# A change to a kernel

A Trainium2 kernel in Tile. Each change is traced through the code before it is run; then its result is given, and at the end why.

## The inputs

From the reference program:

~~~python
D_MODEL = 1024
BATCH = 1
SEQ = 1024
DEPTH = 1
MIX_WIDTH = D_MODEL
SGU_GROUPS = 4
SGU_CH = D_MODEL // 8
SGU_WIDTH = SGU_GROUPS * SGU_CH
CHUNK = 128
DIFF_HEADS = 4
DIFF_QK_DIM = D_MODEL // 16
DIFF_V_DIM = 2 * DIFF_QK_DIM
DIFF_QK_WIDTH = DIFF_HEADS * 2 * DIFF_QK_DIM
DIFF_WIDTH = DIFF_HEADS * DIFF_V_DIM
Q_BLOCK = 128
IN_WIDTH = 2 * SGU_WIDTH + 2 * DIFF_QK_WIDTH + DIFF_WIDTH
MEM_LEN = 256
MEM_HEADS = 4
MEM_HEAD_DIM = D_MODEL // MEM_HEADS
MEM_WIDTH = MEM_HEADS * MEM_HEAD_DIM
N_GROUPS = 4
EXPERTS_PER_GROUP = 8
N_EXPERTS = N_GROUPS * EXPERTS_PER_GROUP
TOP_K = 2
D_EXPERT = D_MODEL // 2
EXPERT_BLOCK = 128
RMS_EPS = 1e-6
LN_EPS = 1e-5
kernel_name = "hymba_sgu_diffattn_alibi_memxattn_hmoe"
_drawn_inputs = setup_inputs
def setup_inputs(seed: int = 0) -> dict:
    key = jax.random.key(seed)
    ks = jax.random.split(key, 32)
    L, D = DEPTH, D_MODEL
    f32 = jnp.float32
    def nrm(k, shape, scale):
        return jax.random.normal(k, shape, f32) * scale
    def gain(k, shape):
        return 1.0 + 0.05 * jax.random.normal(k, shape, f32)
    return {
        "x": jax.random.normal(ks[0], (BATCH, SEQ, D), f32),
        "mem": jax.random.normal(ks[1], (BATCH, MEM_LEN, D), f32),
        "norm_mix": gain(ks[2], (L, D)),
        "w_in": nrm(ks[3], (L, D, IN_WIDTH), D ** -0.5),
        "sgu_ln_g": gain(ks[4], (L, SGU_GROUPS, SGU_CH)),
        "sgu_ln_b": nrm(ks[5], (L, SGU_GROUPS, SGU_CH), 0.02),
        "sgu_w": nrm(ks[6], (L, SGU_GROUPS, CHUNK, CHUNK), CHUNK ** -0.5),
        "sgu_b": gain(ks[7], (L, SGU_GROUPS, CHUNK)),
        "lambda_q1": nrm(ks[8], (L, DIFF_QK_DIM), 0.1),
        "lambda_k1": nrm(ks[9], (L, DIFF_QK_DIM), 0.1),
        "lambda_q2": nrm(ks[10], (L, DIFF_QK_DIM), 0.1),
        "lambda_k2": nrm(ks[11], (L, DIFF_QK_DIM), 0.1),
        "diff_subln": gain(ks[12], (L, DIFF_V_DIM)),
        "w_out": nrm(ks[13], (L, MIX_WIDTH, D), MIX_WIDTH ** -0.5),
        "norm_xq": gain(ks[14], (L, D)),
        "norm_mem": gain(ks[15], (L, D)),
        "w_q_mem": nrm(ks[16], (L, D, MEM_WIDTH), D ** -0.5),
        "w_kv_mem": nrm(ks[17], (L, D, 2 * MEM_WIDTH), D ** -0.5),
        "w_o_mem": nrm(ks[18], (L, MEM_WIDTH, D), MEM_WIDTH ** -0.5),
        "norm_ffn": gain(ks[19], (L, D)),
        "w_router_group": nrm(ks[20], (L, D, N_GROUPS), D ** -0.5),
        "b_router_group": nrm(ks[21], (L, N_GROUPS), 0.01),
        "w_router_expert": nrm(ks[22], (L, D, N_EXPERTS), D ** -0.5),
        "b_router_expert": nrm(ks[23], (L, N_EXPERTS), 0.01),
        "w_gate": nrm(ks[24], (L, N_EXPERTS, D, D_EXPERT), D ** -0.5),
        "w_up": nrm(ks[25], (L, N_EXPERTS, D, D_EXPERT), D ** -0.5),
        "w_down": nrm(ks[26], (L, N_EXPERTS, D_EXPERT, D), D_EXPERT ** -0.5),
        "norm_final": gain(ks[27], (D,)),
    }
def setup_inputs(seed=0):
    import zlib
    import numpy as np
    out = dict(_drawn_inputs(seed))
    spreads = {}
    factors = {'sgu_ln_b': 5.135,
     'lambda_k1': 6.537,
     'lambda_q2': 6.65,
     'norm_xq': 4.556,
     'norm_mem': 4.337,
     'b_router_group': 64.0,
     'b_router_expert': 44.244,
     'norm_ffn': 4.809}
    for name, (base, spread) in spreads.items():
        noise = np.random.default_rng([zlib.crc32(name.encode()), seed]).standard_normal(out[name].shape)
        drawn = base * np.exp(spread * noise) if base else spread * noise
        out[name] = __import__('jax').numpy.asarray(drawn.astype(out[name].dtype))
    for name, factor in factors.items():
        out[name] = (out[name] * factor).astype(out[name].dtype)
    return out
~~~

## The kernel

This version passes the check below. Parts that the changes do not touch are left out, as marked.

~~~python
import math
from contextlib import ExitStack
import concourse.bass as bass
import concourse.tile as tile
from concourse import mybir
from concourse.masks import make_identity
F32 = mybir.dt.float32
F32R = mybir.dt.float32r
I32 = mybir.dt.int32
AF = mybir.ActivationFunctionType
OP = mybir.AluOpType
AX = mybir.AxisListType
PSUM = bass.MemoryType.PSUM
DRAM = bass.MemoryType.DRAM
S = 1024
D = 1024
KT = 8
H = 512
NE = 32
# ... lines 20 to 26 stand in the diff
    def run(self, *gens):
        live = [[g, 0.0] for g in gens]
        while live:
# ... lines 30 to 50 left out
                live.remove(pick)
def tile_layer(tc, a, out):
    nc = tc.nc
# ... lines 54 to 59 stand in the diff
    mm = nc.tensor.matmul
    tt = nc.vector.tensor_tensor
    red = nc.vector.tensor_reduce
    def unit(name, shape, dt=F32):
        return up.tile(shape, dt, name=name, tag="u", bufs=NU)
    def half(name, shape=(128, H), dt=F32):
        return up.tile(list(shape), dt, name=name, tag="v", bufs=NV)
    def ps1(name="ps"):
        return psum.tile([128, 512], F32, name=name, tag="ps", bufs=4)
    def ps2(name="pd"):
        return psum.tile([128, 1024], F32, name=name, tag="pd", bufs=2)
    def mm3(o, sh, sl, mh, ml, start, stop):
        mm(o, sh, mh, start=start, stop=False)
        mm(o, sh, ml, start=False, stop=False)
        mm(o, sl, mh, start=False, stop=stop)
    def split(hi, lo, src):
        nc.scalar.copy(hi, src)
        nc.vector.tensor_sub(lo, src, hi.bitcast(F32))
# ... lines 78 to 96 stand in the diff
    make_identity(nc, ident)
    ones = cp.tile([128, 128], F32, name="ones")
    nc.vector.memset(ones, 1.0)
    def col(name, n=KT):
        t = cp.tile([128, n], F32, name="c_" + name)
        nc.sync.dma_start(t, a[name])
        return t
    def row(t, ap, n):
# ... lines 105 to 111 stand in the diff
    plan = []
    def add_cols(w, c0):
        plan.append((w[:, c0:c0 + 128], 8))
# ... lines 115 to 135 stand in the diff
        add_cols(a["w_q_mem"], f * 128)
# ... lines 137 to 143 stand in the diff
            for w in (wg, wu):
                for q in range(4):
                    plan.append((w[e, q * 256:(q + 1) * 256, :], 2))
        if e > 0:
            for k in range(4):
                plan.append((wd[e - 1, k * 128:(k + 1) * 128, :], 1))
    raws, parts = {}, {}
    ptr = {"load": 0, "split": 0, "use": 0}
    ahead = {"load": 3, "split": 1}
    def pump():
        while ptr["load"] < min(len(plan), ptr["use"] + ahead["load"]):
            j = ptr["load"]
            src, k = plan[j]
            raw = unit("raw", [128, 1024])
            nc.sync.dma_start(raw.rearrange("p (k c) -> p k c", k=k), src.rearrange("(k p) c -> p k c", p=128))
            raws[j] = raw
            ptr["load"] += 1
        while ptr["split"] < min(ptr["load"], ptr["use"] + ahead["split"]):
            j = ptr["split"]
            raw = raws.pop(j)
            hi = unit("whi", [128, 1024], F32R)
            lo = unit("wlo", [128, 1024], F32R)
            split(hi, lo, raw)
            parts[j] = (hi, lo)
            ptr["split"] += 1
    def take():
        j = ptr["use"]
        ptr["use"] += 1
# ... lines 172 to 227 stand in the diff
            yield 1.3, 0.0
# ... lines 229 to 236 stand in the diff
                wh, wl = take()
                for t in range(2):
# ... lines 239 to 289 stand in the diff
            p = ps1("pp")
            hs = slice(h * H, (h + 1) * H)
            for k in range(KT):
                mm3(p, wh[:, k], wl[:, k], hTh[k][:, hs], hTl[k][:, hs], k == 0, k == KT - 1)
                if k % 2 and k < 7:
                    yield 1.28, 0.0
            evac(h, p)
            yield 1.28, 0.0
    def proj_p(evac):
        w = [take() for _ in range(2)]
        for t2 in range(4):
            p = ps1("pp")
            for j in range(2):
                ts = slice((2 * t2 + j) * 128, (2 * t2 + j + 1) * 128)
                for k in range(KT):
                    wh, wl = w[k // 4]
                    mm3(p[:, j * 256:(j + 1) * 256], hTh[k][:, ts], hTl[k][:, ts], wh[:, k % 4], wl[:, k % 4],
                        k == 0, k == KT - 1)
                    if k == 3:
                        yield 1.3, 0.0
# ... lines 310 to 316 stand in the diff
    def attn_consts():
        for i, n in enumerate(("lambda_q1", "lambda_k1", "lambda_q2", "lambda_k2")):
            row(lam4[:, i], a[n], 64)
        nc.sync.dma_start(subg, a["diff_subln"])
        for i in range(2):
            nc.vector.scalar_tensor_tensor(lam4[:, 2 * i], lam4[:, 2 * i], 1.0, lam4[:, 2 * i + 1], op0=OP.mult,
                                           op1=OP.mult, accum_out=lam[:, i:i + 1])
        nc.scalar.activation(lam[:, 2:4], lam[:, 0:2], AF.Exp)
        nc.vector.scalar_tensor_tensor(lam[:, 0:1], lam[:, 2:3], 0.8 - 0.6 * math.exp(-0.0), lam[:, 3:4],
# ... lines 326 to 338 stand in the diff
            if t2 % 2 == 0:
# ... lines 340 to 350 stand in the diff
        bias = unit("bias", [128, S])
        nc.gpsimd.iota(bias, pattern=[[-1, S]], base=896, channel_multiplier=1, allow_small_or_imprecise_dtypes=True)
        nc.gpsimd.tensor_scalar(bias, bias, -slope, 0.0, op0=OP.mult, op1=OP.add)
        nc.gpsimd.affine_select(bias, bias, pattern=[[-1, S]], compare_op=OP.is_ge, fill=NEG, base=896,
                                channel_multiplier=1)
        ot = unit("ot", [128, S])
        A, ready = {}, {}
        def score(i):
# ... lines 359 to 361 left out
            pr = []
            for m in range(2):
# ... lines 364 to 369 left out
                nc.vector.tensor_tensor_reduce(out=pe[:, :nk], in0=s[:, :nk], in1=bias[:, 896 - q0:1024],
                                               scale=1.0, scalar=NEG, op0=OP.add, op1=OP.max,
# ... lines 372 to 378 left out
            nc.vector.reciprocal(stt[:, 6:8], stt[:, 4:6])
            tt(stt[:, 7:8], stt[:, 7:8], lam[:, 0:1], op=OP.mult)
            nc.gpsimd.tensor_scalar(pr[1][:, :nk], pr[1][:, :nk], stt[:, 7:8], 0.0, op0=OP.mult, op1=OP.add)
            nc.vector.scalar_tensor_tensor(pr[0][:, :nk], pr[0][:, :nk], stt[:, 6:7], pr[1][:, :nk],
                                           op0=OP.mult, op1=OP.subtract)
            A[i] = pr[0]
            merge.t += 0
            ready[i] = merge.t + 0.00125 * nk + 2.5 + 0.006 * nk
            yield 0.00125 * nk + 0.1, 0.3 + 0.001 * nk
# ... lines 388 to 393 stand in the diff
            for b2 in range(0, nkb, 2):
                pt = ps1("pt")
                last = b2 == nkb - 2
# ... lines 397 to 419 left out
            nc.scalar.copy(ot[:, g * 256:(g + 1) * 256], po[:, :256])
        order = [score(0), score(1), score(2), av(0), score(3), score(4), av(1), score(5), score(6), av(2), score(7),
                 av(3)]
        for s in order:
            for x in s:
                yield x
        if hd % 2:
# ... lines 427 to 441 stand in the diff
        w = unit("sgw", [128, 2, 4, 128])
        nc.sync.dma_start(w[:, 0], a["sgu_wT"].rearrange("g s t -> s g t"))
        nc.gpsimd.affine_select(w[:, 0], w[:, 0], pattern=[[0, 4], [1, 128]], compare_op=OP.is_ge, fill=0.0, base=0,
                                channel_multiplier=-1)
        lg = sm.tile([128, 8], F32, name="lngb")
        nc.sync.dma_start(lg[:, 0:4], a["sgu_ln_g"])
        nc.sync.dma_start(lg[:, 4:8], a["sgu_ln_b"])
        row(w[:, 1].rearrange("p g t -> p (g t)"), a["sgu_b"], 512)
        sg["w"], sg["g"] = w, lg
    def sgu_bias():
# ... lines 452 to 454 left out
        for g in range(4):
            nc.vector.scalar_tensor_tensor(w[:, 1, g], pb[:, g * 128:(g + 1) * 128], lg[:, 4 + g:5 + g], w[:, 1, g],
                                           op0=OP.mult, op1=OP.add)
    def sgu(pr):
        w, lg = sg["w"], sg["g"]
        v = []
        bs = sm.tile([128, 8, 2, 6], F32, name="bs")
        mv = sm.tile([128, 8, 2, 2], F32, name="mv")
        rs = sm.tile([128, 8, 2], F32, name="rs")
        def evac(t2, p):
# ... lines 465 to 472 stand in the diff
                    nc.vector.bn_aggr(mv[:, 2 * t2 + t, g], bs[:, 2 * t2 + t, g])
        for x in proj_p(evac):
# ... lines 475 to 484 stand in the diff
                        nc.vector.tensor_scalar(x, x, mv[:, t, g2, 0:1], rs[:, t, g2:g2 + 1], op0=OP.subtract,
# ... lines 486 to 492 stand in the diff
                    mm(p[:, t * 128:(t + 1) * 128], v[h][:, t, g], w[:, 0, gg], start=True, stop=True)
                sp = half("sp", (128, 4, 128))
                nc.vector.scalar_tensor_tensor(sp, p.rearrange("p (t c) -> p t c", t=4), lg[:, gg:gg + 1],
# ... lines 496 to 554 stand in the diff
            q = unit("qmh", [128, 2, H], F32R), unit("qml", [128, 2, H], F32R)
            for d in range(2):
                wh, wl = w[d]
                p = ps1("pp")
                for k in range(KT):
# ... lines 560 to 573 stand in the diff
        kk = unit("kmhl", [128, 2, 2, 256], F32R)
        split(kk[:, 0], kk[:, 1], kr)
        vr = half("kr", (128, 2, 256))
        nc.sync.dma_start(vr, vmd[:, :, hd * 256:(hd + 1) * 256])
# ... lines 578 to 587 stand in the diff
                ts = slice(t * 128, (t + 1) * 128)
                for d in range(2):
                    mm3(s[:, t * 256:(t + 1) * 256], qh[:, d, ts], ql[:, d, ts], kk[:, 0, d], kk[:, 1, d],
                        d == 0, d == 1)
                if t == 1:
                    yield 1.3, 0.0
            mx = sm.tile([128, 12], F32, name="mx", bufs=2)
            s3 = s.rearrange("p (t k) -> p t k", t=4)
            red(mx[:, 0:4], s3, axis=AX.X, op=OP.max, negate=True)
            pe = unit("pe", [128, 4, 256])
            for t in range(4):
                nc.scalar.activation(pe[:, t], s3[:, t], AF.Exp, bias=mx[:, t:t + 1], accum_out=mx[:, 4 + t:5 + t])
            nc.vector.reciprocal(mx[:, 8:12], mx[:, 4:8])
# ... lines 601 to 608 stand in the diff
                p = ps1("pt")
                for t in range(4):
                    nc.tensor.transpose(p[:, t * 128:(t + 1) * 128], pe[:, t, b * 128:(b + 1) * 128], ident)
                x = unit("pthl", [128, 2, H], F32R)
                split(x[:, 0], x[:, 1], p)
                pt.append(x)
            yield 0.9, 2.0
            for d in range(2):
                p = ps1("po")
                ds_ = slice(d * 128, (d + 1) * 128)
                for b in range(2):
                    mm3(p, vk[:, 0, b, ds_], vk[:, 1, b, ds_], pt[b][:, 0], pt[b][:, 1], b == 0, b == 1)
                o = unit("om", [128, 2, H], F32R)
# ... lines 622 to 633 stand in the diff
    desc = cp.tile([128, 8], F32, name="desc")
    wr = cp.tile([128, KT, 64], F32, name="wr36")
    rb = cp.tile([128, 36], F32, name="rb")
    Mc = cp.tile([128, 9, NE], F32, name="Mc")
    Mx = cp.tile([128, 8, 2, NE], F32, name="Mx")
    rk = cp.tile([128, 8, 2], F32, name="rk")
    ws = cp.tile([128, 8, 2], F32, name="wsel")
    tab = cp.tile([128, 2, NE], F32, name="tab")
    idx = cp.tile([128, NE], I32, name="idx")
    gfb = {}
    def route_consts():
        nc.gpsimd.affine_select(tri, ones, pattern=[[1, 128]], compare_op=OP.is_gt, fill=0.0, base=0,
                                channel_multiplier=-1)
        nc.gpsimd.iota(iot, pattern=[[1, 128]], base=0, channel_multiplier=0, allow_small_or_imprecise_dtypes=True)
        nc.gpsimd.iota(tok1, pattern=[[128, 8]], base=1, channel_multiplier=1, allow_small_or_imprecise_dtypes=True)
        nc.gpsimd.iota(desc, pattern=[[-1, 8]], base=8, channel_multiplier=0, allow_small_or_imprecise_dtypes=True)
        nc.vector.memset(wr, 0.0)
        nc.sync.dma_start(wr[:, :, 0:4], a["w_router_group"].rearrange("(k p) c -> p k c", p=128))
        nc.sync.dma_start(wr[:, :, 4:36], a["w_router_expert"].rearrange("(k p) c -> p k c", p=128))
        for k in range(KT):
            nc.vector.tensor_scalar(wr[:, k, 0:36], wr[:, k, 0:36], gffn[:, k:k + 1], None, op0=OP.mult)
        row(rb[:, 0:4], a["b_router_group"], 4)
        row(rb[:, 4:36], a["b_router_expert"], 32)
        nc.vector.memset(Mc[:, 0], 0.0)
    def route(hf, lt, r3):
        N = 4
        T = slice(4 * hf, 4 * hf + 4)
        def tl(name, *sh):
            return sm.tile([128] + list(sh), F32, name="r_" + name)
# ... lines 663 to 688 left out
        red(el, el4, axis=AX.X, op=OP.add)
        m1, o1 = top(el, 8, "a")
        nc.vector.scalar_tensor_tensor(el, o1, NEG, el, op0=OP.mult, op1=OP.add)
        m2, o2 = top(el, 8, "b")
        ex = tl("ex", N)
        tt(ex, m2, m1, op=OP.subtract)
# ... lines 695 to 703 left out
        pr = ps1()
# ... lines 705 to 707 left out
        red(gs, ge, axis=AX.X, op=OP.add)
# ... lines 709 to 740 left out
        nc.vector.tensor_scalar(tmp, src, 0.0, 8192.0, op0=OP.is_equal, op1=OP.mult)
# ... lines 742 to 744 left out
    def mem_out(hf):
        hs = slice(hf * H, (hf + 1) * H)
        rows = [unit("rows", [128, D]) for _ in range(4)]
        plg = ps1("plg")
        pend = []
        def tail(f, x2):
            mm(plg[:64], wr[:, f], x2, start=(f == 0), stop=(f == KT - 1))
            pt = ps1("pt")
            for t in range(4):
# ... lines 754 to 787 stand in the diff
            rr = slice(hf * H + t * 128, hf * H + (t + 1) * 128)
            nc.sync.dma_start(x2d[rr, :], rows[t])
        yield 2.0, 3.0
        for x in route(hf, lt, c[:, 0:4]):
            yield x
        if hf == 1:
            to_index(idx, tab[:, 0], Mc[:, 0])
        for t in range(4):
            rr = slice(hf * H + t * 128, hf * H + (t + 1) * 128)
            tr = unit("trow", [128, D])
            nc.vector.scalar_tensor_tensor(tr, rows[t], c[:, t:t + 1], gfb["t"], op0=OP.mult, op1=OP.mult)
            nc.sync.dma_start(td[rr, :], tr)
    def seq(*gens):
        for g in gens:
            for x in g:
                yield x
# ... lines 804 to 827 stand in the diff
        nc.gpsimd.memset(t, 0.0)
    ahead["load"], ahead["split"] = 24, 7
    def gather(e):
        x = xg[e % 2]
        nc.gpsimd.indirect_dma_start(out=x, out_offset=None, in_=td[:, :],
                                     in_offset=bass.IndirectOffsetOnAxis(ap=idx[:, e:e + 1], axis=0),
                                     bounds_check=S - 1, oob_is_err=False)
    xts = {}
    def x_t(e):
        x = xg[e % 2]
        px = ps2("px")
# ... lines 839 to 842 left out
        xts[e] = (xh, xl)
    hts = {}
    def gate_up(e):
        xh, xl = xts.pop(e)
        gu = []
        for w in range(2):
            p = ps1("pgu")
            for q in range(4):
                wh, wl = take()
                for k2 in range(2):
                    k = 2 * q + k2
                    ks = slice(k * 128, (k + 1) * 128)
# ... lines 855 to 858 left out
        tt(hh, hh, gu[1], op=OP.mult)
# ... lines 860 to 868 left out
    def down(e):
        x = hts.pop(e)
        py = ps2("py")
        for k in range(4):
            wh, wl = take()
            ks = slice(k * 128, (k + 1) * 128)
# ... lines 875 to 878 left out
        nc.scalar.activation(y, py, AF.Copy, scale=tab[:, 1, e:e + 1])
# ... lines 880 to 913 left out
    with tc.If(nr > 0):
        pre = [op.tile([128, NE], F32, name="pre%d" % i) for i in range(2)]
# ... lines 916 to 938 left out
        nc.vector.tensor_reduce(ob, big, axis=AX.X, op=OP.add)
# ... lines 940 to 967 left out
        with tc.For_i(0, nr, 1) as b:
# ... lines 969 to 978 left out
            px = ps2()
            for k in range(KT):
                nc.tensor.transpose(px[:, k * 128:(k + 1) * 128], x[:, k * 128:(k + 1) * 128], ident)
            xt = xg[1]
            nc.vector.tensor_copy(xt, px)
            gu = []
            for w in (wg, wu):
                p = ps1()
                for q in range(4):
                    raw = unit("oraw", [128, 2, 512])
# ... lines 989 to 1003 left out
            for k in range(4):
                raw = unit("oraw", [128, 1024])
# ... lines 1006 to 1010 left out
            nc.scalar.activation(y, py, AF.Copy, scale=wt[:, 0:1])
            nc.gpsimd.indirect_dma_start(out=x2d[:, :], out_offset=bass.IndirectOffsetOnAxis(ap=ix[:, 0:1], axis=0),
                                         in_=y, in_offset=None, bounds_check=S - 1, oob_is_err=False,
                                         compute_op=OP.add)
    gfin = unit("gfin", [128, D])
    row(gfin, a["norm_final"], D)
    for t in range(8):
        rr = slice(t * 128, (t + 1) * 128)
# ... lines 1019 to 1027 stand in the diff
def _arrays(inp):
    import numpy as np
    c = np.ascontiguousarray
# ... lines 1031 to 1033 left out
    r["memT"] = c(f["mem"][0].T)
# ... lines 1035 to 1065 left out
~~~

## The check

Each version is built for the chip and then run in the instruction-level simulator with its race detector on. The run must end, and the outputs must be finite and agree with the reference within bounds. A version can fail by a data race, a semaphore race, a deadlock, NaN or inf, wrong values, a read of memory that it has not written, or a refusal by the build. The simulator fills memory that was never written with NaN and refuses most reads of bytes that still belong to an earlier tile. Tile gives a tile its slot at its first write; tiles of one tag take their slots in the order in which the code first writes them, while other ready work may be reordered; a deadlock over slots is found when the kernel is built.

## Change 1, to the kernel above

~~~diff
--- before.py
+++ after.py
@@ -20,7 +20,7 @@
 NOV = 16
 NEG = -1.0e30
 NU = 43
-NV = 6
+NV = 7
 class Merge:
     def __init__(self):
         self.t = 0.0
@@ -54,6 +54,7 @@
     ctx = ExitStack()
     cp = ctx.enter_context(tc.tile_pool(name="consts", bufs=1))
     up = ctx.enter_context(tc.tile_pool(name="units", bufs=1))
+    sm = ctx.enter_context(tc.tile_pool(name="small", bufs=1))
     psum = ctx.enter_context(tc.tile_pool(name="psum", bufs=1, space=PSUM))
     dram = ctx.enter_context(tc.tile_pool(name="dram", bufs=1, space=DRAM))
     merge = Merge()
@@ -78,19 +79,15 @@
     def split_s(hi, lo, src, s):
         nc.scalar.activation(hi, src, AF.Copy, scale=s)
         nc.vector.scalar_tensor_tensor(lo, src, s, hi.bitcast(F32), op0=OP.mult, op1=OP.subtract)
-    def rfac(dst, src, n, eps):
-        nc.vector.tensor_scalar(dst, src, 1.0 / n, eps, op0=OP.mult, op1=OP.add)
-        nc.scalar.activation(dst, dst, AF.Sqrt)
-        nc.vector.reciprocal(dst, dst)
-    def rfac_n(dst, src, n, eps, w):
-        v, q = w
+    def rsq(dst, src, n, eps, name):
+        w = sm.tile([128, 3] + list(dst.shape[1:]), F32, name="w_" + name, bufs=2)
+        v, t, y = w[:, 0], w[:, 1], w[:, 2]
         nc.vector.tensor_scalar(v, src, 1.0 / n, eps, op0=OP.mult, op1=OP.add)
-        nc.scalar.activation(dst, v, AF.Sqrt)
-        nc.vector.reciprocal(dst, dst)
-        tt(q, dst, dst, op=OP.mult)
-        tt(q, q, v, op=OP.mult)
-        nc.vector.tensor_scalar(q, q, -0.5, 1.5, op0=OP.mult, op1=OP.add)
-        tt(dst, dst, q, op=OP.mult)
+        nc.vector.tensor_scalar(y.bitcast(I32), v.bitcast(I32), -0.5, 1597463007.0, op0=OP.mult, op1=OP.add)
+        for i in range(3):
+            nc.vector.scalar_tensor_tensor(t, y, -0.5, y, op0=OP.mult, op1=OP.mult)
+            tt(t, t, v, op=OP.mult)
+            nc.vector.scalar_tensor_tensor(dst if i == 2 else y, t, 1.5, y, op0=OP.add, op1=OP.mult)
     def bc(x, shape):
         return x.to_broadcast(shape)
     ident = cp.tile([128, 128], F32, name="ident")
@@ -105,7 +102,7 @@
         nc.sync.dma_start(t, bass.AP(tensor=ap.tensor, offset=ap.offset, ap=[[0, 128], [1, n]]))
     kmd = dram.tile([128, KT, 256], F32, name="kmd")
     vmd = dram.tile([128, 2, D], F32, name="vmd")
-    mixd = dram.tile([512, S], F32, name="mixd")
+    mixd = dram.tile([896, S], F32, name="mixd")
     x1d = dram.tile([D, S], F32, name="x1d")
     x2d = dram.tile([S, D], F32, name="x2d")
     td = dram.tile([S, D], F32, name="td")
@@ -115,21 +112,21 @@
     def add_pair(w, c0):
         for q in range(2):
             plan.append((w[q * 512:(q + 1) * 512, c0:c0 + 256], 4))
+    w_in = a["w_in"]
     for c in range(8):
         add_cols(a["w_kv_mem"], c * 128)
-    for h in range(2):
-        for q in range(4):
-            plan.append((a["w_kv_mem"][q * 256:(q + 1) * 256, D + h * 512:D + (h + 1) * 512], 2))
-    w_in = a["w_in"]
+    for p in range(2):
+        add_pair(w_in, 512 + 256 * p)
+        add_cols(w_in, 256 * p)
+        add_cols(w_in, 256 * p + 128)
     for hd in range(4):
         add_cols(w_in, 1024 + 128 * hd)
         add_cols(w_in, 1536 + 128 * hd)
         if hd % 2 == 0:
             add_pair(w_in, 2048 + 128 * hd)
-    for p in range(2):
-        add_pair(w_in, 512 + 256 * p)
-        add_cols(w_in, 256 * p)
-        add_cols(w_in, 256 * p + 128)
+    for h in range(2):
+        for q in range(4):
+            plan.append((a["w_kv_mem"][q * 256:(q + 1) * 256, D + h * 512:D + (h + 1) * 512], 2))
     for f in range(8):
         add_cols(a["w_out"], f * 128)
     for f in range(8):
@@ -137,7 +134,6 @@
     for h in range(2):
         for f in range(8):
             add_cols(a["w_o_mem"], f * 128)
-    moe0 = len(plan)
     wg, wu, wd = a["w_gate"], a["w_up"], a["w_down"]
     for e in range(NE + 1):
         if e < NE:
@@ -172,56 +168,55 @@
         pump()
         k = plan[j][1]
         return [t.rearrange("p (k c) -> p k c", k=k) for t in parts.pop(j)]
-    memt, mh, ml = [], [], []
     gmem = col("norm_mem")
-    for q in range(2):
-        m = unit("memt", [128, 4, 256])
-        nc.sync.dma_start(m, a["memT"][q * 512:(q + 1) * 512, :].rearrange("(k p) t -> p k t", p=128))
-        memt.append(m)
-        if q == 0:
-            pump()
-    for q in range(2):
-        mh.append(unit("mh", [128, 4, 256], F32R))
-        ml.append(unit("ml", [128, 4, 256], F32R))
-        for k in range(4):
-            split_s(mh[q][:, k], ml[q][:, k], memt[q][:, k], gmem[:, 4 * q + k:4 * q + k + 1])
+    memt, mhl = [], []
+    def load_mem():
+        memt.clear()
+        for q in range(2):
+            m = unit("memt", [128, 4, 256])
+            nc.sync.dma_start(m, a["memT"][q * 512:(q + 1) * 512, :].rearrange("(k p) t -> p k t", p=128))
+            memt.append(m)
+    def split_mem():
+        mhl.clear()
+        for q in range(2):
+            mhl.append((unit("mh", [128, 4, 256], F32R), unit("ml", [128, 4, 256], F32R)))
+            for k in range(4):
+                split_s(mhl[q][0][:, k], mhl[q][1][:, k], memt[q][:, k], gmem[:, 4 * q + k:4 * q + k + 1])
+    load_mem()
+    pump()
     gmix = col("norm_mix")
     gxq = col("norm_xq")
     gffn = col("norm_ffn")
-    hTh = [None] * KT
-    hTl = [None] * KT
+    split_mem()
     mrow = cp.tile([128, 256], F32, name="mrow")
-    mcol = cp.tile([128, 6], F32, name="mcol")
-    km = [unit("km", [128, 4, 256]) for _ in range(2)]
+    mcol = cp.tile([128, 2], F32, name="mcol")
     def mem_stats():
-        macc = half("macc", (128, 256))
+        macc = half("macc", (128, 2, 256))
         for q in range(2):
             msq = unit("msq", [128, 4, 256])
             nc.scalar.activation(msq, memt[q], AF.Square)
-            if q == 0:
-                red(macc, msq.rearrange("p k t -> p t k"), axis=AX.X, op=OP.add)
-            else:
-                m2 = half("m2", (128, 256))
-                red(m2, msq.rearrange("p k t -> p t k"), axis=AX.X, op=OP.add)
-                tt(macc, macc, m2, op=OP.add)
+            red(macc[:, q], msq.rearrange("p k t -> p t k"), axis=AX.X, op=OP.add)
         yield 0.0, 6.0
         pm = ps1()
         for t in range(2):
-            mm(pm[:, 2 * t:2 * t + 2], macc[:, t * 128:(t + 1) * 128], ones[:, 0:2], start=True, stop=True)
-        rfac_n(mcol[:, 0:2], pm[:, 0:4:2], D, 1e-6, (mcol[:, 2:4], mcol[:, 4:6]))
-        yield 0.4, 4.0
+            for q in range(2):
+                mm(pm[:, 2 * t:2 * t + 2], macc[:, q, t * 128:(t + 1) * 128], ones[:, 0:2], start=(q == 0),
+                   stop=(q == 1))
+        rsq(mcol, pm[:, 0:4:2], D, 1e-6, "m")
+        yield 0.4, 2.0
         pr = ps1()
         for t in range(2):
             nc.tensor.transpose(pr[:, t * 128:(t + 1) * 128], bc(mcol[:, t:t + 1], [128, 128]), ident)
         nc.scalar.copy(mrow, pr[:, :256])
         yield 0.2, 0.0
     def mem_k():
+        km = [unit("km", [128, 4, 256]) for _ in range(2)]
         for c in range(8):
             wh, wl = take()
             p = ps1("pmk")
             for k in range(KT):
                 q, r = divmod(k, 4)
-                mm3(p[:, :256], wh[:, k], wl[:, k], mh[q][:, r], ml[q][:, r], k == 0, k == KT - 1)
+                mm3(p[:, :256], wh[:, k], wl[:, k], mhl[q][0][:, r], mhl[q][1][:, r], k == 0, k == KT - 1)
                 if k == 3:
                     yield 1.3, 0.0
             nc.scalar.copy(km[c // 4][:, c % 4], p[:, :256])
@@ -229,8 +224,9 @@
         for q in range(2):
             nc.gpsimd.tensor_tensor(km[q], km[q], bc(mrow[:, None, :], [128, 4, 256]), op=OP.mult)
             nc.sync.dma_start(kmd[:, 4 * q:4 * q + 4, :], km[q])
-        km.clear()
     def mem_v():
+        load_mem()
+        split_mem()
         for h in range(2):
             p = [ps1("pmv") for _ in range(2)]
             for q in range(4):
@@ -239,51 +235,53 @@
                     for k2 in range(2):
                         k = 2 * q + k2
                         ts = slice(t * 128, (t + 1) * 128)
-                        mm3(p[t], mh[k // 4][:, k % 4, ts], ml[k // 4][:, k % 4, ts], wh[:, k2], wl[:, k2],
-                            k == 0, k == KT - 1)
+                        mh, ml = mhl[k // 4]
+                        mm3(p[t], mh[:, k % 4, ts], ml[:, k % 4, ts], wh[:, k2], wl[:, k2], k == 0, k == KT - 1)
                     yield 1.3, 0.0
             for t in range(2):
                 vm = half("vm")
                 nc.scalar.activation(vm, p[t], AF.Copy, scale=mcol[:, t:t + 1])
                 nc.sync.dma_start(vmd[:, t, h * 512:(h + 1) * 512], vm)
-    xcol = cp.tile([128, 24], F32, name="xcol")
+    hTh = [None] * KT
+    hTl = [None] * KT
+    xcol = cp.tile([128, 8], F32, name="xcol")
+    rx = []
     def x_prep():
-        xts = []
-        xacc = unit("xacc", [128, S])
+        xacc = [unit("xacc", [128, S]) for _ in range(2)]
         for k in range(KT):
             xt = unit("xt", [128, S])
             nc.sync.dma_start(xt, a["xT"][k * 128:(k + 1) * 128, :])
-            xts.append(xt)
-            yield 0.0, 1.3
-        yield 0.0, 3.0
-        for k in range(KT):
-            if k == 0:
-                nc.scalar.activation(xacc, xts[k], AF.Square)
+            hTh[k] = unit("hTh", [128, S], F32R)
+            hTl[k] = unit("hTl", [128, S], F32R)
+            split_s(hTh[k], hTl[k], xt, gmix[:, k:k + 1])
+            e = (0, 0, 1, 1, 0, 1, 0, 0)[k]
+            if k in (0, 2):
+                nc.scalar.activation(xacc[e], xt, AF.Square)
             else:
                 sq = unit("xsq", [128, S])
-                nc.scalar.activation(sq, xts[k], AF.Square)
-                (nc.gpsimd if k % 2 else nc.vector).tensor_tensor(xacc, xacc, sq, op=OP.add)
-            yield 0.0, 1.8
-        yield 0.0, 2.0
+                nc.scalar.activation(sq, xt, AF.Square)
+                (nc.vector, nc.gpsimd)[e].tensor_tensor(xacc[e], xacc[e], sq, op=OP.add)
+            yield 0.0, 2.4
+        yield 0.0, 1.0
         px = ps1()
         for t in range(KT):
-            mm(px[:, 2 * t:2 * t + 2], xacc[:, t * 128:(t + 1) * 128], ones[:, 0:2], start=True, stop=True)
-        rfac_n(xcol[:, 0:8], px[:, 0:16:2], D, 1e-6, (xcol[:, 8:16], xcol[:, 16:24]))
-        yield 1.7, 4.0
-        rx = unit("rx", [128, S])
+            for e in range(2):
+                mm(px[:, 2 * t:2 * t + 2], xacc[e][:, t * 128:(t + 1) * 128], ones[:, 0:2], start=(e == 0),
+                   stop=(e == 1))
+        rsq(xcol, px[:, 0:16:2], D, 1e-6, "x")
+        yield 1.7, 2.0
+        rx.append(unit("rx", [128, S]))
         for h in range(2):
             pr = ps1()
             for t in range(4):
                 nc.tensor.transpose(pr[:, t * 128:(t + 1) * 128], bc(xcol[:, 4 * h + t:4 * h + t + 1], [128, 128]),
                                     ident)
-            nc.scalar.copy(rx[:, h * H:(h + 1) * H], pr)
+            nc.scalar.copy(rx[0][:, h * H:(h + 1) * H], pr)
             yield 0.5, 0.6
-        for k in range(KT):
-            (nc.gpsimd if k % 2 else nc.vector).tensor_tensor(xts[k], xts[k], rx, op=OP.mult)
-            hTh[k] = unit("hTh", [128, S], F32R)
-            hTl[k] = unit("hTl", [128, S], F32R)
-            split_s(hTh[k], hTl[k], xts[k], gmix[:, k:k + 1])
-            yield 0.0, 1.5
+    def scaled(h, p):
+        q = half("pr")
+        tt(q, p, rx[0][:, h * H:(h + 1) * H], op=OP.mult)
+        return q
     def proj_t(evac):
         wh, wl = take()
         for h in range(2):
@@ -310,7 +308,6 @@
                 if j:
                     evac(t2, p)
                 yield 1.3, 0.0
-    sm = ctx.enter_context(tc.tile_pool(name="small", bufs=1))
     lam4 = sm.tile([128, 4, 64], F32, name="lam4")
     lam = cp.tile([128, 4], F32, name="lam")
     subg = cp.tile([128, 1], F32, name="subg")
@@ -326,13 +323,18 @@
                                        op0=OP.add, op1=OP.subtract)
     qk = {}
     vv = {}
+    done = set()
+    def until(key):
+        if key not in done:
+            yield 0.0, lambda: key in done
     def proj_qk(hd):
         qk[hd] = [unit(n, [128, S], F32R) for n in ("qh", "ql", "kh", "kl")]
         qh, ql, kh, kl = qk[hd]
-        for x in proj_t(lambda h, p: split_s(qh[:, h * H:(h + 1) * H], ql[:, h * H:(h + 1) * H], p, 0.125)):
+        for x in proj_t(lambda h, p: split_s(qh[:, h * H:(h + 1) * H], ql[:, h * H:(h + 1) * H], scaled(h, p), 0.125)):
             yield x
-        for x in proj_t(lambda h, p: split(kh[:, h * H:(h + 1) * H], kl[:, h * H:(h + 1) * H], p)):
+        for x in proj_t(lambda h, p: split(kh[:, h * H:(h + 1) * H], kl[:, h * H:(h + 1) * H], scaled(h, p))):
             yield x
+        done.add(("qk", hd))
     def proj_v(pr):
         vv[pr] = ([], [])
         def evac(t2, p):
@@ -340,11 +342,15 @@
                 vv[pr][0].append(unit("vh", [128, 4, 256], F32R))
                 vv[pr][1].append(unit("vl", [128, 4, 256], F32R))
             o = 2 * (t2 % 2)
-            p3 = p.rearrange("p (t c) -> p t c", t=2)
-            split(vv[pr][0][-1][:, o:o + 2], vv[pr][1][-1][:, o:o + 2], p3)
+            for t in range(2):
+                split_s(vv[pr][0][-1][:, o + t], vv[pr][1][-1][:, o + t], p[:, t * 256:(t + 1) * 256],
+                        xcol[:, 2 * t2 + t:2 * t2 + t + 1])
         for x in proj_p(evac):
             yield x
+        done.add(("v", pr))
     def attn(hd):
+        for x in until(("qk", hd)):
+            yield x
         qh, ql, kh, kl = qk.pop(hd)
         vs = slice((hd % 2) * 128, (hd % 2 + 1) * 128)
         slope = 2.0 ** (-8.0 * (hd + 1) / 4)
@@ -388,6 +394,8 @@
         def wait(t):
             return max(0.0, t - merge.t)
         def av(g):
+            for x in until(("v", hd // 2)):
+                yield x
             yield 0.0, wait(ready[2 * g + 1])
             po = ps1("po")
             nkb = 2 * g + 2
@@ -427,15 +435,31 @@
             vv.pop(hd // 2)
         osq = unit("osq", [128, S])
         nc.scalar.activation(osq, ot, AF.Square)
-        yield 0.0, 2.0
+        if hd < 3:
+            done.add(("attn", hd))
+        yield 0.0, 1.5
+        pq = ps1("pq")
+        for t in range(KT):
+            mm(pq[:, 2 * t:2 * t + 2], osq[:, t * 128:(t + 1) * 128], ones[:, 0:2], start=True, stop=True)
+        oc = sm.tile([128, 8], F32, name="oc", bufs=2)
+        rsq(oc, pq[:, 0:16:2], 128 * 0.64, 1e-6 / 0.64, "o")
+        yield 0.9, 2.0
+        if hd == 3:
+            mix[7] = (unit("mixh", [128, S], F32R), unit("mixl", [128, S], F32R))
         for h in range(2):
-            pq = ps1("pq")
+            pr = ps1("pq")
             hs = slice(h * H, (h + 1) * H)
-            mm(pq, ones, osq[:, hs], start=True, stop=True)
-            rfac(osq[:, hs], pq, 128 * 0.64, 1e-6 / 0.64)
-            nc.vector.scalar_tensor_tensor(ot[:, hs], ot[:, hs], subg[:, 0:1], osq[:, hs], op0=OP.mult, op1=OP.mult)
-            yield 0.9, 0.0
-        nc.sync.dma_start(mixd[128 * hd:128 * (hd + 1), :], ot)
+            for t in range(4):
+                nc.tensor.transpose(pr[:, t * 128:(t + 1) * 128], bc(oc[:, 4 * h + t:4 * h + t + 1], [128, 128]), ident)
+            nc.vector.scalar_tensor_tensor(ot[:, hs], ot[:, hs], subg[:, 0:1], pr, op0=OP.mult, op1=OP.mult)
+            if hd == 3:
+                split(mix[7][0][:, hs], mix[7][1][:, hs], ot[:, hs])
+            yield 0.45, 0.0
+        if hd < 3:
+            nc.sync.dma_start(mixd[512 + 128 * hd:640 + 128 * hd, :], ot)
+            done.add(("mixd", hd))
+        else:
+            done.add(("attn", 3))
     mix = {}
     sg = {}
     def sgu_consts():
@@ -465,8 +489,9 @@
             if t2 % 2 == 0:
                 v.append(unit("v", [128, 4, 2, 128]))
             o = 2 * (t2 % 2)
-            nc.scalar.activation(v[-1][:, o:o + 2].rearrange("p t g c -> p t (g c)"),
-                                 p.rearrange("p (t c) -> p t c", t=2), AF.Gelu)
+            for t in range(2):
+                nc.scalar.activation(v[-1][:, o + t].rearrange("p g c -> p (g c)"), p[:, t * 256:(t + 1) * 256],
+                                     AF.Gelu, scale=xcol[:, 2 * t2 + t:2 * t2 + t + 1])
             for t in range(2):
                 for g in range(2):
                     nc.vector.bn_stats(bs[:, 2 * t2 + t, g], v[-1][:, o + t, g])
@@ -475,10 +500,10 @@
             yield x
         us = [unit("u", [128, S]) for _ in range(2)]
         for g in range(2):
-            for x in proj_t(lambda h, p: nc.scalar.activation(us[g][:, h * H:(h + 1) * H], p, AF.Gelu)):
+            for x in proj_t(lambda h, p: nc.scalar.activation(us[g][:, h * H:(h + 1) * H], scaled(h, p), AF.Gelu)):
                 yield x
             if g == 0:
-                rfac(rs, mv[:, :, :, 1], 1.0, 1e-5)
+                rsq(rs.rearrange("p t g -> p (t g)"), mv.rearrange("p t g s -> p (t g) s")[:, :, 1], 1.0, 1e-5, "ln")
                 for t in range(KT):
                     for g2 in range(2):
                         x = v[t // 4][:, t % 4, g2]
@@ -486,7 +511,6 @@
                                                 op1=OP.mult)
         for g in range(2):
             gg = 2 * pr + g
-            mix[gg] = (unit("mixh", [128, S], F32R), unit("mixl", [128, S], F32R))
             for h in range(2):
                 p = ps1()
                 for t in range(4):
@@ -496,59 +520,75 @@
                                                bc(w[:, 1, None, gg], [128, 4, 128]), op0=OP.mult, op1=OP.add)
                 hs = slice(h * H, (h + 1) * H)
                 tt(us[g][:, hs], us[g][:, hs], sp.rearrange("p t c -> p (t c)"), op=OP.mult)
-                split(mix[gg][0][:, hs], mix[gg][1][:, hs], us[g][:, hs])
                 yield 0.85, 0.0
-    def load_mix(hd):
+            nc.sync.dma_start(mixd[128 * gg:128 * (gg + 1), :], us[g])
+    def load_mix(k):
         raw = unit("mraw", [128, S])
-        nc.sync.dma_start(raw, mixd[128 * hd:128 * (hd + 1), :])
-        mix[4 + hd] = (unit("mixh", [128, S], F32R), unit("mixl", [128, S], F32R))
-        split(mix[4 + hd][0], mix[4 + hd][1], raw)
+        nc.sync.dma_start(raw, mixd[128 * k:128 * (k + 1), :])
+        mix[k] = (unit("mixh", [128, S], F32R), unit("mixl", [128, S], F32R))
+        split(mix[k][0], mix[k][1], raw)
     h2 = {}
     acc = {}
     r2 = {}
-    def colsum(key, src, first):
-        if first:
-            acc[key] = half("acc")
-            nc.scalar.activation(acc[key], src, AF.Square)
+    def colsum(key, src, f):
+        sq = half("acc" if f == 0 else "sq")
+        nc.scalar.activation(sq, src, AF.Square)
+        if f == 0:
+            acc[key] = [sq]
+        elif f < KT - 1:
+            nc.gpsimd.tensor_tensor(acc[key][0], acc[key][0], sq, op=OP.add)
         else:
-            sq = half("sq")
-            nc.scalar.activation(sq, src, AF.Square)
-            nc.gpsimd.tensor_tensor(acc[key], acc[key], sq, op=OP.add)
+            acc[key].append(sq)
+    def colsum_out(key, p):
+        for t in range(4):
+            for i, q in enumerate(acc[key]):
+                mm(p[:, 2 * t:2 * t + 2], q[:, t * 128:(t + 1) * 128], ones[:, 0:2], start=(i == 0), stop=(i == 1))
     def out_proj():
+        for k in range(4):
+            load_mix(k)
+        for hd in range(3):
+            for x in until(("mixd", hd)):
+                yield x
+            load_mix(4 + hd)
         for f in range(KT):
             x1 = unit("x1", [128, S])
             nc.sync.dma_start(x1, a["xT"][f * 128:(f + 1) * 128, :])
             wh, wl = take()
             h2[f] = (unit("h2h", [128, S], F32R), unit("h2l", [128, S], F32R))
-            for h in range(2):
+            p = [ps1("pp") for _ in range(2)]
+            ks = [(k, h) for h in range(2) for k in range(8)] if f else \
+                [(k, h) for h in range(2) for k in range(7)] + [(7, 0), (7, 1)]
+            for k, h in ks:
+                if k == 7:
+                    for x in until(("attn", 3)):
+                        yield x
                 hs = slice(h * H, (h + 1) * H)
-                p = ps1("pp")
-                for j in range(KT):
-                    k = (j + 4) % 8
-                    mm3(p, wh[:, k], wl[:, k], mix[k][0][:, hs], mix[k][1][:, hs], j == 0, j == KT - 1)
-                tt(x1[:, hs], x1[:, hs], p, op=OP.add)
-                split_s(h2[f][0][:, hs], h2[f][1][:, hs], x1[:, hs], gxq[:, f:f + 1])
-                colsum(h, x1[:, hs], f == 0)
-                yield 5.1, 0.0
+                mm3(p[h], wh[:, k], wl[:, k], mix[k][0][:, hs], mix[k][1][:, hs], k == 0, k == KT - 1)
+                if k in (1, 3, 5):
+                    yield 1.28, 0.0
+                if k == 7:
+                    tt(x1[:, hs], x1[:, hs], p[h], op=OP.add)
+                    split_s(h2[f][0][:, hs], h2[f][1][:, hs], x1[:, hs], gxq[:, f:f + 1])
+                    colsum(h, x1[:, hs], f)
+                    yield 1.28, 0.0
             nc.sync.dma_start(x1d[f * 128:(f + 1) * 128, :], x1)
         mix.clear()
     def r2_rows(h):
-        c = sm.tile([128, 12], F32, name="r2c", bufs=2)
+        c = sm.tile([128, 4], F32, name="r2c", bufs=2)
         p = ps1()
-        for t in range(4):
-            mm(p[:, 2 * t:2 * t + 2], acc[h][:, t * 128:(t + 1) * 128], ones[:, 0:2], start=True, stop=True)
-        rfac_n(c[:, 0:4], p[:, 0:8:2], D / 256.0, 1e-6 * 256.0, (c[:, 4:8], c[:, 8:12]))
-        yield 0.9, 3.5
+        colsum_out(h, p)
+        rsq(c, p[:, 0:8:2], D / 256.0, 1e-6 * 256.0, "r")
+        yield 0.9, 2.0
         pr = ps1()
         for t in range(4):
             nc.tensor.transpose(pr[:, t * 128:(t + 1) * 128], bc(c[:, t:t + 1], [128, 128]), ident)
         r2[h] = half("r2")
         nc.scalar.copy(r2[h], pr)
+        done.add(("r2", h))
         yield 0.45, 0.0
     qm = {}
     om = {}
-    odone = set()
-    def proj_qm(hd, pre=None):
+    def proj_qm(hd):
         w = [take() for _ in range(2)]
         for h in range(2):
             hs = slice(h * H, (h + 1) * H)
@@ -560,14 +600,14 @@
                     mm3(p, wh[:, k], wl[:, k], h2[k][0][:, hs], h2[k][1][:, hs], k == 0, k == KT - 1)
                     if k % 2 and k < 7:
                         yield 1.28, 0.0
-                if pre and h == 0 and d == 0:
-                    for x in pre:
-                        yield x
+                for x in until(("r2", h)):
+                    yield x
                 qf = half("qf")
                 tt(qf, p, r2[h], op=OP.mult)
                 split(q[0][:, d], q[1][:, d], qf)
                 yield 1.28, 0.0
             qm[hd, h] = q
+            done.add(("qm", hd, h))
     def mem_attn(hd):
         kr = half("kr", (128, 2, 256))
         nc.sync.dma_start(kr, kmd[:, 2 * hd:2 * hd + 2, :])
@@ -578,10 +618,10 @@
         vk = unit("vmhl", [128, 2, 2, 256], F32R)
         split(vk[:, 0], vk[:, 1], vr)
         yield 0.0, 0.0
-        P = {}
+        P, rdy = {}, {}
         def score(h):
-            while (hd, h) not in qm:
-                yield 0.0, lambda: (hd, h) in qm
+            for x in until(("qm", hd, h)):
+                yield x
             qh, ql = qm.pop((hd, h))
             s = ps2("ps_m")
             for t in range(4):
@@ -601,8 +641,10 @@
             for t in range(4):
                 nc.vector.tensor_scalar(pe[:, t], pe[:, t], mx[:, 8 + t:9 + t], None, op0=OP.mult)
             P[h] = pe
-            yield 1.3, 5.5
+            rdy[h] = merge.t + 6.5
+            yield 1.3, 0.0
         def values(h):
+            yield 0.0, max(0.0, rdy[h] - merge.t)
             pe = P.pop(h)
             pt = []
             for b in range(2):
@@ -622,12 +664,9 @@
                 split(o[:, 0], o[:, 1], p)
                 om[2 * hd + d, h] = o
                 yield 1.3, 0.0
-            odone.add((hd, h))
-        for h in range(2):
-            for x in score(h):
-                yield x
-            for x in values(h):
-                yield x
+            done.add(("om", hd, h))
+        for x in seq(score(0), score(1), values(0), values(1)):
+            yield x
     tri = cp.tile([128, 128], F32, name="tri")
     iot = cp.tile([128, 128], F32, name="iot")
     tok1 = cp.tile([128, 8], F32, name="tok1")
@@ -754,34 +793,41 @@
                 nc.tensor.transpose(pt[:, t * 128:(t + 1) * 128], x2[:, t * 128:(t + 1) * 128], ident)
             for t in range(4):
                 nc.scalar.copy(rows[t][:, f * 128:(f + 1) * 128], pt[:, t * 128:(t + 1) * 128])
-        open_ = []
-        for f in range(KT):
-            wh, wl = take()
-            p = ps1("pp")
-            x2 = half("x2")
-            nc.sync.dma_start(x2, x1d[f * 128:(f + 1) * 128, hs])
-            for k in range(KT):
-                if k == 6 and (3, hf) not in odone:
-                    yield 0.0, lambda: (3, hf) in odone
+        def fin(f, p, x2):
+            tt(x2, x2, p, op=OP.add)
+            colsum(("x2", hf), x2, f)
+            if pend:
+                tail(*pend.pop())
+            pend.append((f, x2))
+        grp = {}
+        todo = [(f, 0, 8) for f in range(KT)]
+        if hf == 0:
+            todo = [(0, 0, 6), (1, 0, 6), (0, 6, 8), (1, 6, 8)] + todo[2:]
+        for f, k0, k1 in todo:
+            if k0 == 0:
+                x2 = half("x2")
+                nc.sync.dma_start(x2, x1d[f * 128:(f + 1) * 128, hs])
+                grp[f] = (take(), ps1("pp"), x2)
+            (wh, wl), p, x2 = grp[f]
+            for k in range(k0, k1):
+                if k == 6:
+                    for x in until(("om", 3, hf)):
+                        yield x
                 o = om[k, hf]
                 mm3(p, wh[:, k], wl[:, k], o[:, 0], o[:, 1], k == 0, k == KT - 1)
                 if k in (1, 3, 5):
                     yield 1.28, 0.0
-            tt(x2, x2, p, op=OP.add)
-            colsum(("x2", hf), x2, f == 0)
-            if pend:
-                tail(*pend.pop())
-            pend.append((f, x2))
-            yield 2.6, 0.0
+            if k1 == 8:
+                fin(f, p, x2)
+                yield 1.28, 0.0
         for k in range(KT):
             om.pop((k, hf))
         yield 0.0, 0.8
         tail(*pend.pop())
         pr = ps1()
-        for t in range(4):
-            mm(pr[:, 2 * t:2 * t + 2], acc["x2", hf][:, t * 128:(t + 1) * 128], ones[:, 0:2], start=True, stop=True)
-        c = sm.tile([128, 12], F32, name="r3c", bufs=2)
-        rfac_n(c[:, 0:4], pr[:, 0:8:2], D, 1e-6, (c[:, 4:8], c[:, 8:12]))
+        colsum_out(("x2", hf), pr)
+        c = sm.tile([128, 4], F32, name="r3c", bufs=2)
+        rsq(c, pr[:, 0:8:2], D, 1e-6, "r")
         lt = half("lt", (64, H))
         nc.scalar.copy(lt, plg[:64])
         for t in range(4):
@@ -804,24 +850,21 @@
     def now(f, *args):
         f(*args)
         yield 0.0, 0.0
-    merge.run(mem_stats(), seq(mem_k(), mem_v()), x_prep())
+    sgu_consts()
     attn_consts()
-    merge.run(seq(proj_qk(0), proj_v(0)))
-    merge.run(attn(0), proj_qk(1))
-    merge.run(attn(1), seq(proj_qk(2), proj_v(1)))
-    sgu_consts()
-    merge.run(attn(2), seq(proj_qk(3), now(sgu_bias)))
-    merge.run(attn(3), sgu(0))
-    route_consts()
-    merge.run(sgu(1), seq(*[now(load_mix, hd) for hd in range(4)]))
-    merge.run(out_proj())
-    merge.run(proj_qm(0, pre=seq(r2_rows(0), r2_rows(1))))
+    merge.run(mem_stats(), x_prep(), mem_k())
+    merge.run(now(sgu_bias), seq(sgu(0), sgu(1), proj_qk(0), proj_v(0)))
+    merge.run(seq(*[attn(hd) for hd in range(4)]),
+              seq(proj_qk(1), until(("attn", 0)), proj_qk(2), until(("attn", 1)), proj_v(1), proj_qk(3), mem_v(),
+                  out_proj()), now(route_consts))
+    merge.run(seq(r2_rows(0), r2_rows(1)), proj_qm(0))
     for hd in range(3):
         merge.run(mem_attn(hd), proj_qm(hd + 1))
     h2.clear()
     gfb["t"] = unit("gfb", [128, D])
     row(gfb["t"], a["norm_ffn_row"], D)
     merge.run(mem_attn(3), mem_out(0))
+    ahead["load"] = 20
     merge.run(mem_out(1))
     xg = [unit("xg", [128, D]) for i in range(2)]
     for t in xg:
@@ -1019,9 +1062,9 @@
         xf = unit("xf", [128, D])
         nc.sync.dma_start(xf, x2d[rr, :])
         sq = unit("xfs", [128, D])
-        rr4 = op.tile([128, 4], F32, name="rfin", bufs=4)
+        rr4 = op.tile([128, 2], F32, name="rfin", bufs=4)
         nc.scalar.activation(sq, xf, AF.Square, accum_out=rr4[:, 0:1])
-        rfac_n(rr4[:, 1:2], rr4[:, 0:1], D, 1e-6, (rr4[:, 2:3], rr4[:, 3:4]))
+        rsq(rr4[:, 1:2], rr4[:, 0:1], D, 1e-6, "f")
         nc.vector.scalar_tensor_tensor(sq, xf, rr4[:, 1:2], gfin, op0=OP.mult, op1=OP.mult)
         nc.scalar.dma_start(out[rr, :], sq)
     ctx.close()
~~~

### Trace

1. Hunks in order.
 - `NV` 6→7.
 - Pool `sm` opens earlier.
 - `rfac`/`rfac_n` become `rsq`, with `w_*` tags at bufs=2.
 - `mixd` grows to 896 rows, and the plan is reordered.
 - The memory prologue becomes `load_mem`/`split_mem`; `mcol` and `xcol` shrink, and `macc` becomes [128,2,256].
 - `x_prep` splits unnormalised x. `scaled` and `xcol` apply the norm after the projections.
 - `until`/`done` gates are added. The attention tail uses `oc`, transposes and `mix[7]`.
 - SGU output goes to `mixd`. `colsum` keeps two tiles.
 - `out_proj`, `proj_qm`, `mem_attn` and `mem_out` are reordered, the merges change, and `ahead["load"] = 20` is set.

2. `rsq` arithmetic. Is the integer line legal and accurate enough? VectorE computes in fp32, and the Trainium skill says integers are exact only below 2^24, so `v.bitcast(I32)` near 10^9 is rounded by about 64 units. That is a seed error near 1e-5, below the seed's own 3.4 percent. The result stays positive and under 2^31. Each trip computes t = -0.5·y·y, then t·v, then (t+1.5)·y, and errors run about 3e-2, 2e-3, 5e-6, then fp32 rounding. Only `v` reads PSUM, as a single input. `t`, `y` and `v` are written before they are read, and trip i=2 writes `dst`.

3. `rsq` shapes. `mcol` [128,2] meets `pm[:, 0:4:2]`; `xcol` and `oc` [128,8] meet `0:16:2`; `c` [128,4] meets `0:8:2`. For "ln", both views flatten to [128,16]. Tag "w_r" always carries [128,3,4].

4. Statistics matmuls. Could one group's start spoil another's sum? In `x_prep`, t=0 runs e=0 with start then e=1 adding, before t=1 starts. A start clears bits over the bank, not data, so columns 0:2 are already complete. t=7 ends the same way. `mem_stats` and `colsum_out` have the same nesting. For `colsum`, f=0 makes `[sq]`, f=1..6 add into it, and f=7 appends, so i runs 0,1 with stop at 1. In `x_prep` the `e` map starts accumulator 0 at k=0 and accumulator 1 at k=2, and every later add has an initialised target.

5. Moved normalisation. Does every projection regain the factor? q and k use `scaled(h, p)` with `rx` (one column per token). SGU u uses it too, before Gelu. SGU v applies `scale=xcol[:, 2*t2+t]`, where partitions are tokens. `proj_v` passes the same column to `split_s`. All five paths are covered, and the first merge ends after `rx` and `xcol` are written.

6. Plan against `take`. Plan: 8 key columns; SGU pair+2 columns, twice; q0 k0 v0; q1 k1; q2 k2 v1; q3 k3; 8 memory-value pieces; 8 `w_out`. Takes: `mem_k` 8, `sgu(0)`, `sgu(1)`, `proj_qk(0)`, `proj_v(0)`, `proj_qk(1)`, `proj_qk(2)`, `proj_v(1)`, `proj_qk(3)`, `mem_v`, `out_proj`. They agree. In `mem_out(0)` takes occur only where `k0 == 0`, giving f=0,1,2...7 despite the split order.

7. Names and first readers. `mrow` is read at the end of `mem_k`, after about 20 units of its work, while `mem_stats` writes it after about 8; that gating is by merge time only, and the merge body is left out. `mem_v` reloads `memt` and `mhl` before use. `mixd` rows 0–511 are written in the second merge, and `load_mix(4+hd)` waits on ("mixd", hd), which is added after the store is emitted. `mix[7]` exists before ("attn",3). `wr`, `tri` and the others are created before the merges run, and `seq` is bound before any generator body needs it.

8. Do the gates form a cycle? `attn(0)` needs qk0 and v0, both finished earlier. qk1 is ungated, qk2 needs attn0, v1 needs attn1, and qk3 follows. attn2 needs qk2 and v1, while v1 waits only for attn1. attn3 needs qk3. `out_proj` needs mixd 0..2 and attn3. Every edge points backwards.

9. PSUM "ps", four slots. At `out_proj` f=0 two `pp` tiles are held for k=7. Attention then has two slots: `po` plus one `pt`, later `pq` plus `pr`. `mem_v` likewise holds two. In `mem_out(0)`, `plg` and two groups hold three while `mem_attn(3)` takes `pt` or `po` one at a time, so the fourth suffices. `fin(0)` calls no `tail`, since `pend` is empty; at `fin(1)` group 0 is already free.

10. Units, 43 slots. During qk3: 16 hT, `rx`, qk2, qk3 and vv1 (12), weights 6, plus attention work. The old `attn(2)` step held the same set with `sgw` in place of `rx`. The old attn1 step carried two v pairs, which the ("attn",1) gate now avoids. `out_proj` waiting at k=7: 14 mix, `x1`, weights 6, attention about 16 to 18, so 37 to 39; `h2[0]` has no slot before its first write. Afterwards 16 mix, 16 `h2`, 6 weights, `x1`: 39.

11. Is `mem_attn(2)` with `proj_qm(3)` too full, now that both scores precede the values? At late values(1): `h2` 16, weights 8, `om` 12, `vk` 1, `pt` 2, new q 2 to 4, which is 41 to 43 at most, with `pe` released by its transposes. At score(1): 16+8+8+2+2+2+2, 40, or 42 if the first q is still held. Tight but not over.

12. Last merge: with load 20 there are 19 raws, 4 split units, 8 `om`, 4 `rows`, `gfb` and up to 4 `trow`: 40.

13. Halves, seven slots. At the end of `out_proj` four are held (two per h). `r2[0]` is written after acc[0] is consumed, and `qf` adds one. `mem_out` needs about six.

14. Space: one half adds 2 KiB, and `w_*` adds about 1 KiB, partly offset by smaller `xcol`, `r2c` and `r3c`. Several small tiles are in omitted lines, so no total can be formed. Omitted lines could also use a removed name; none printed does.

15. New attention tail. `oc` gives one factor per token. The transposed broadcast fills `pr` with that factor along the free axis, and `ot·subg·pr` has one PSUM input. 128·0.64 and 1e-6/0.64 keep the 0.8 factor.

16. Weighing: no printed fault stands. The riskiest new access is the k=7 read of `mix[7]` while `out_proj` holds two PSUM slots; `yield x` under `until(("attn", 3))`, with two slots left for attention, closes it. Residual doubt is the 43-slot margin and the unseen space total. The forecast is a pass.

Verdict before the run: it passes the check (chance of passing: 77 in 100).

### Result

The version passed the check.

## Why change 1 passed

A near version deadlocked:

~~~text
DeadlockException: Deadlock detected!
Tile p1_2743 (needed by I-2744, InstCustomDveAnt from kernel.py::378) is waiting for a slot of tag 'u' of pool 'units' (bufs=43); all of that tag's slots are held by bias_2385, hTh_169, hTh_210, hTh_251, hTh_307, hTh_352, hTh_393, hTh_434, hTh_475, hTl_170, hTl_211, hTl_252, hTl_308, hTl_353, hTl_394, hTl_435, hTl_476, kh_1826, kh_2313, kl_1827, kl_2314, ot_2391, p0_2578, p0_2719, qh_1824, qh_2311, ql_1825, ql_2312, raw_2622, raw_2628, rx_547, vh_1641, vh_1749, vh_2698, vl_1642, vl_1750, vl_2699, whi_2474, whi_2624, whi_2630, wlo_2475, wlo_2625, wlo_2631.
[cut]
~~~

From that version to this one:

~~~diff
--- before.py
+++ after.py
@@ -352,6 +352,4 @@
         for x in until(("qk", hd)):
             yield x
-        for x in until(("v", hd // 2)):
-            yield x
         qh, ql, kh, kl = qk.pop(hd)
         vs = slice((hd % 2) * 128, (hd % 2 + 1) * 128)
@@ -397,4 +395,6 @@
             return max(0.0, t - merge.t)
         def av(g):
+            for x in until(("v", hd // 2)):
+                yield x
             yield 0.0, wait(ready[2 * g + 1])
             po = ps1("po")
@@ -856,5 +856,5 @@
     merge.run(now(sgu_bias), seq(sgu(0), sgu(1), proj_qk(0), proj_v(0)))
     merge.run(seq(*[attn(hd) for hd in range(4)]),
-              seq(proj_qk(1), until(("attn", 0)), proj_qk(2), proj_v(1), until(("attn", 1)), proj_qk(3), mem_v(),
+              seq(proj_qk(1), until(("attn", 0)), proj_qk(2), until(("attn", 1)), proj_v(1), proj_qk(3), mem_v(),
                   out_proj()), now(route_consts))
     merge.run(seq(r2_rows(0), r2_rows(1)), proj_qm(0))
~~~

The place that decided it is the unit pool during `attn(1)`. `until(("attn", 1)), proj_v(1), proj_qk(3)` keeps it right: pair 1's values start only after `vv.pop(hd // 2)` and `done.add(("attn", hd))` for head 1.

The near version ran `proj_v(1)` before that gate, beside `attn(1)`. Its message lists all 43 slots: hTh and hTl 16, `rx` 1, two q/k sets 8, `vh`/`vl` 6, weights and raws 8, `bias`, `ot` and two `p0`. Two value tiles of each kind are likely pair 0; `vh_2698` and `vl_2699` are pair 1, which nothing can release before head 2. `proj_p` also takes two weight pieces at once. `p1_2743`, likely the partner of `p0_2719`, finds no slot. The rule, from the message and the build's slot rule: a tile needs a free slot at its first write.

The older kernel also ran `proj_v(1)` beside `attn(1)`, but scaled x beforehand and kept no `rx` there.

The value gate moved too, though the slots did not require it: left at the head's start it would only hold head 2 until `proj_v(1)` ends. In `av`, head 2's scores may run while `proj_v(1)` does; `proj_qk(3)` comes afterwards, when pair 0 is gone.

On a chip. No chip run of this version is shown, and a pass in the simulator leaves that open.

The trace in hindsight. Step 10 decided it: "The old attn1 step carried two v pairs, which the ("attn",1) gate now avoids" is the near version's fault. It did not count `proj_v(1)` beside `attn(2)`, where weights take 8: 16+1+4+4+8 = 33, leaving ten for attention.

Step 9 is false in "`plg` and two groups hold three": `plg` is first written in `tail`, called from `fin(1)` after both groups are read, so two are held at that wait.

Step 16 named the `mix[7]` wait as riskiest; the near run points to the units beside `attn(1)`.

Steps 7 (merge body) and 14 (space) rested on left-out lines; 10 used an estimated attention count. The result settles slots and space, and values in the simulator only.

To carry over. When generators are regrouped around a pool that is nearly full, and a new long-lived tile such as `rx` is added, count the slots at every overlap, including producers whose tiles wait for a later consumer. Where the count leaves no room for a second set, check that a gate starts the producer only after the previous set is released.
